# A change to a kernel

A Trainium2 kernel in Tile. Each change is traced through the code before it is run; then its result is given, and at the end why.

## The inputs

From the reference program:

~~~python
D_MODEL = 1024
BATCH = 1
SEQ = 256
DEPTH = 1
MOBA_HEADS = 8
MOBA_HEAD_DIM = 64
MOBA_WIDTH = MOBA_HEADS * MOBA_HEAD_DIM
MOBA_ROT_DIM = MOBA_HEAD_DIM // 4
MOBA_BLOCK = 256
MOBA_TOPK = 3
MOBA_Q_CHUNK = 128
MLA_HEADS = 8
MLA_NOPE = 64
MLA_ROPE = 32
MLA_V = 64
MLA_Q_LORA = 384
MLA_KV_LORA = 256
MLA_WIDTH = MLA_HEADS * MLA_V
MLA_Q_BLOCK = 128
ROPE_THETA = 500000.0
D_FF = 4 * D_MODEL
EPS = 1e-6
IN_WIDTH = 3 * MOBA_WIDTH + MLA_Q_LORA + MLA_KV_LORA + MLA_ROPE + 2 * D_MODEL
D_MIX = D_MODEL
D_A = D_MIX // 2
D_B = D_MIX - D_A
A_GROUPS = 8
A_GROUP_DIM = D_A // A_GROUPS
CHUNK = 128
B_HEADS = 8
HEAD_DIM = D_B // B_HEADS
DILATED_BRANCHES = ((128, 1), (512, 4), (2048, 16))
ROPE_THETA_2 = 10000.0
D_IN = 2 * D_A + 3 * D_B
N_KEYS = 128
N_EXPERTS = N_KEYS * N_KEYS
PEER_HEADS = 8
PEER_TOPK = 16
D_KEY = 256
PEER_TOKEN_BLOCK = 128
_drawn_inputs = setup_inputs
def setup_inputs(seed=0):
    out = dict(first_inputs(seed))
    for name, value in second_inputs(seed + 1).items():
        if name != "x":
            out[name + "_2"] = value
    return out
def setup_inputs(seed=0):
    import zlib
    import numpy as np
    out = dict(_drawn_inputs(seed))
    spreads = {}
    factors = {'b_gate': 8.0,
     'norm1_g_2': 3.334,
     'ln_v_g_2': 18.437,
     'ln_v_b_2': 17.411,
     'b_spatial_2': 18.636,
     'out_norm_a_g_2': 20.526,
     'out_norm_b_g_2': 18.256,
     'norm2_g_2': 14.881,
     'final_norm_g_2': 8.361}
    for name, (base, spread) in spreads.items():
        noise = np.random.default_rng([zlib.crc32(name.encode()), seed]).standard_normal(out[name].shape)
        drawn = base * np.exp(spread * noise) if base else spread * noise
        out[name] = __import__('jax').numpy.asarray(drawn.astype(out[name].dtype))
    for name, factor in factors.items():
        out[name] = (out[name] * factor).astype(out[name].dtype)
    return out
~~~

## The kernel

This version passes the check below. Parts that the changes do not touch are left out, as marked.

~~~python
from contextlib import ExitStack
import numpy as np
import concourse.bass as bass
import concourse.tile as tile
from concourse import mybir
from concourse._compat import with_exitstack
F32 = mybir.dt.float32
F32R = mybir.dt.float32r
I32 = mybir.dt.int32
U32 = mybir.dt.uint32
AF = mybir.ActivationFunctionType
OP = mybir.AluOpType
# ... lines 13 to 15 left out
P = 128
S = 256
TB = 2
D = 1024
KB = 8
EPS = 1e-6
NEG = -1.0e30
LOW = -3.0e38
NE = 16384
# ... lines 25 to 32 stand in the diff
C_I50 = C_FREQ + 24
C_TOK = C_I50 + 50
C_N = C_TOK + 2
STAIR = [(0, 0, 1, 16), (16, 1, 1, 8), (24, 2, 1, 5), (29, 3, 1, 4), (33, 4, 1, 3), (36, 5, 3, 2), (42, 8, 8, 1)]
NCAND = 50
# ... lines 38 to 44 stand in the diff
    for tb in range(TB):
        i = tb * P + np.arange(P)[:, None]
        j = np.arange(S)[None, :]
        n = (np.abs(i - j) <= 64).astype(np.float64) + ((i - j) % 4 == 0) + ((i - j) % 16 == 0)
        c[:, C_DIL + tb * S:C_DIL + (tb + 1) * S] = np.where(n > 0, 8.0 * np.log(np.maximum(n, 1.0)), NEG)
    inv = np.float32(1.0) / (np.float32(10000.0) ** (np.arange(0, 64, 2, dtype=np.float32) / np.float32(64)))
    for tb in range(TB):
        ang = (tb * P + np.arange(P, dtype=np.float32))[:, None] * inv[None, :]
        c[:, C_R2 + tb * 64:C_R2 + tb * 64 + 32] = np.cos(ang)
        c[:, C_R2 + tb * 64 + 32:C_R2 + tb * 64 + 64] = np.sin(ang)
    for o, r in ((0, 16), (8, 32)):
        f = np.float32(500000.0) ** (-np.arange(r // 2, dtype=np.float32) * np.float32(2.0 / r))
        c[:, C_FREQ + o:C_FREQ + o + r // 2] = f
    c[:, C_I50:C_I50 + NCAND] = np.arange(NCAND)
    c[:, C_TOK] = np.arange(P)
    c[:, C_TOK + 1] = P + np.arange(P)
    return c
@with_exitstack
def block_kernel(ctx: ExitStack, tc: tile.TileContext, a, out, dbg=None):
    nc = tc.nc
    vec, act, pe, pool = nc.vector, nc.scalar, nc.tensor, nc.gpsimd
    const = ctx.enter_context(tc.tile_pool(name="const", bufs=1))
    ring = ctx.enter_context(tc.tile_pool(name="ring", bufs=1))
    small = ctx.enter_context(tc.tile_pool(name="small", bufs=4))
    hp = ctx.enter_context(tc.tile_pool(name="hp", bufs=1))
    ps = ctx.enter_context(tc.tile_pool(name="ps", bufs=1, space=PSUM))
    dram = ctx.enter_context(tc.tile_pool(name="dram", bufs=1, space=DRAM))
    xres = dram.tile([P, TB, D], F32, name="xres")
    gd = dram.tile([NE * S, 1], F32, name="gd")
    def dump(name, t):
# ... lines 75 to 85 stand in the diff
        for n in pieces:
# ... lines 87 to 93 stand in the diff
    def mm3(p, xh, xl, yh, yl, first, last):
        pe.matmul(p, xh, yh, start=first, stop=False)
        pe.matmul(p, xh, yl, start=False, stop=False)
        pe.matmul(p, xl, yh, start=False, stop=last)
    def split(p, h, l):
        act.activation(h, p, AF.Copy)
        vec.tensor_tensor(l, p, h.bitcast(F32), op=OP.subtract)
    def acc(shape):
        return ps.tile(shape, F32, name="acc", bufs=4)
    def mid(shape):
# ... lines 104 to 131 stand in the diff
        g = pl.tile([P, n], F32, name=tag, bufs=2 if tag == "gain" else 1)
        ap = a[name]
        act.dma_start(out=g[:, :n], in_=bass.AP(tensor=ap.tensor, offset=ap.offset, ap=[[0, P], [1, n]]))
        return g[:, :n]
    def transpose_split(src, nk, dsth, dstl):
        for k0 in range(0, nk, 4):
            n = min(4, nk - k0)
            p = tps([P, 4, P])
            for k in range(n):
                pe.transpose(p[:, k, :], src[:, (k0 + k) * P:(k0 + k + 1) * P], ident)
# ... lines 142 to 155 stand in the diff
            vec.tensor_tensor(x[:, c], x[:, c], y[:, c], op=OP.add)
    def project(xh, xl, nk, blocks):
        got = []
        for name, u0, units, w, emit in blocks:
            ws = []
            for n, pieces in enumerate(units):
                for (h, l), c in zip(weights(name, u0 + n, pieces), pieces):
                    ws += [(h[:, j:j + w], l[:, j:j + w]) for j in range(0, c, w)]
            got.append((ws, w, emit))
        for tb in range(TB):
            for ws, w, emit in got:
                p = acc([P, 512])
                for k in range(nk):
                    mm3(p[:, :w], xh[:, tb, k, :], xl[:, tb, k, :], *ws[k], k == 0, k == nk - 1)
                emit(tb, p[:, :w])
    def rows_product(xh, xl, name, done):
        ws = [w for u in range(4) for w in weights(name, u)]
        for tb in range(TB):
            pp = [acc([P, 512]) for b in range(2)]
            for k in range(KB):
                for b in range(2):
# ... lines 177 to 194 stand in the diff
        x1, x2 = src[:, :, :half], src[:, :, half:]
        for d, y1, y2, op in ((dst[:, :, :half], x1, x2, OP.subtract), (dst[:, :, half:], x2, x1, OP.add)):
            t = wk.tile([P, 2, 8, 32], F32, name="rope_t", bufs=2)
            ta, tb_ = t[:, 0, :nh, :half], t[:, 1, :nh, :half]
            vec.tensor_tensor(ta, y1, c, op=OP.mult)
            vec.tensor_tensor(tb_, y2, s, op=OP.mult)
            vec.tensor_tensor(d, ta, tb_, op=op)
    def attention(wk, qT, kT, v, nkt, mask, scale, dst, tb):
        nk = nkt * P
        hg = 512 // nk
        po = acc([P, 512])
        sums = small.tile([P, 8], F32, name="at_sum")
        for gi in range(8 // hg):
            heads = [2 * hg * (gi // 2) + gi % 2 + 2 * n for n in range(hg)]
            p = mid([P, hg, nk])
            for n, h in enumerate(heads):
# ... lines 211 to 217 stand in the diff
            vec.tensor_scalar(m[:, :hg], m[:, :hg], -scale, None, op0=OP.mult)
            for n, h in enumerate(heads):
                act.activation(s[:, n, :], s[:, n, :], AF.Exp, bias=m[:, n:n + 1], scale=scale,
                               accum_out=sums[:, h:h + 1])
            pt = tps([P, 4, P])
            for n in range(hg):
                for kt in range(nkt):
                    pe.transpose(pt[:, n * nkt + kt, :], s[:, n, kt * P:(kt + 1) * P], ident)
            st = wk.tile([P, 4, P], F32, name="at_t", bufs=2)
            act.activation(st, pt, AF.Copy)
            for n, h in enumerate(heads):
# ... lines 229 to 231 left out
        rs = small.tile([P, 8], F32, name="at_r")
        vec.reciprocal(rs, sums)
        vec.tensor_tensor(dst.rearrange("p (h d) -> p h d", h=8), po.rearrange("p (h d) -> p h d", h=8),
                          rs.unsqueeze(2).to_broadcast([P, 8, 64]), op=OP.mult)
    def heads_T(src, nblk, width, dst):
        p = tps([P, 4, P])
        for b in range(nblk):
            pe.transpose(p[:width, b, :], src[:, b * width:(b + 1) * width], ident)
        act.activation(dst[:width], p[:width, :nblk, :], AF.Copy)
    def pair(t):
        return lambda h, tb: t[64 * (h % 2):64 * (h % 2) + 64, tb, h // 2, :]
    def gelu(dst, p, wk):
        c = float(np.sqrt(2.0 / np.pi))
        y = wk.tile([P, 512], F32, name="ge_y", bufs=1)
        x = wk.tile([P, 512], F32, name="ge_x", bufs=1)
        act.activation(y, p, AF.Square)
        act.activation(x, p, AF.Copy)
        vec.tensor_scalar(y, y, 0.044715, 1.0, op0=OP.mult, op1=OP.add)
        vec.tensor_tensor(y, y, x, op=OP.mult)
        act.activation(y, y, AF.Tanh, scale=c)
        vec.tensor_scalar(y, y, 0.5, 0.5, op0=OP.mult, op1=OP.add)
        vec.tensor_tensor(dst, y, x, op=OP.mult)
# ... lines 254 to 299 stand in the diff
    ckl = wk.tile([P, TB, 4, P], F32R, name="obl")
    krr = [wk.tile([P, 1, 32], F32, name=f"krr{tb}") for tb in range(TB)]
    qaT = wk.tile([P, TB, 4, P], F32, name="qaT")
    kaT = wk.tile([P, TB, 4, P], F32, name="kaT")
    va = wk.tile([P, TB, 512], F32, name="va")
# ... lines 305 to 307 left out
    def cnat(p):
        c = wk.tile([P, 512], F32, name="cnat", bufs=2)
        if p is not None:
            act.activation(c[:, :p.shape[1]], p, AF.Copy)
# ... lines 312 to 315 left out
    def emit_ckv(tb, p):
        c = cnat(p)
        rope(krr[tb], c[:, 256:288].rearrange("p (h d) -> p h d", h=1), rcos[:, tb, 8:24], rsin[:, tb, 8:24], 1, 16, wk)
        norm_parts(wk, c[:, :256], 256, gkv, ckh[:, tb], ckl[:, tb])
    def emit_rot(dst):
        def emit(tb, p):
            c = cnat(p)
            rope(c.rearrange("p (h d) -> p h d", h=8)[:, :, :16], p.rearrange("p (h d) -> p h d", h=8)[:, :, :16],
                 rcos[:, tb, 0:8], rsin[:, tb, 0:8], 8, 8, wk)
            heads_T(c, 4, P, dst[:, tb])
        return emit
    def emit_va(tb, p):
        act.activation(va[:, tb, :], p, AF.Copy)
    def emit_uq(b):
        def emit(tb, p):
            c = cnat(p)
            rope(c[:, :384].rearrange("p (h d) -> p h d", h=4)[:, :, 64:],
                 p.rearrange("p (h d) -> p h d", h=4)[:, :, 64:], rcos[:, tb, 8:24], rsin[:, tb, 8:24], 4, 16, wk)
            heads_T(c[:, :384], 4, 96, qbT[:, tb, 4 * b:4 * b + 4, :])
        return emit
    def emit_ukv(b):
        def emit(tb, p):
            pv = p.rearrange("p (h d) -> p h d", h=4)
            c = cnat(None)
            cv = c[:, :384].rearrange("p (h d) -> p h d", h=4)
            act.activation(cv[:, :, :64], pv[:, :, :64], AF.Copy)
            vec.tensor_copy(cv[:, :, 64:], krr[tb].to_broadcast([P, 4, 32]))
            vec.tensor_copy(vb[:, tb, b * 256:(b + 1) * 256].rearrange("p (h d) -> p h d", h=4), pv[:, :, 64:])
            heads_T(c[:, :384], 4, 96, kbT[:, tb, 4 * b:4 * b + 4, :])
# ... lines 345 to 350 stand in the diff
    for b in range(2):
        project(ckh, ckl, 2, [("w_ukv", b, [(1024,)], 512, emit_ukv(b))])
        project(cqh, cql, 3, [("w_uq", b, [(768, 384)], 384, emit_uq(b))])
    oah = wk.tile([P, TB, 4, P], F32R, name="oah")
    oal = wk.tile([P, TB, 4, P], F32R, name="oal")
    obh = wk.tile([P, TB, 4, P], F32R, name="obh")
    obl = wk.tile([P, TB, 4, P], F32R, name="obl")
    caus = [cst[:, C_CAUS + 128:C_CAUS + 256], cst[:, C_CAUS:C_CAUS + 256]]
    gates = wk.tile([P, 16, S], F32, name="gates")
    for tb in range(TB):
# ... lines 361 to 363 left out
    for tb in range(TB):
        o = wk.tile([P, 512], F32, name="onat", bufs=2)
        attention(wk, lambda h, t: qbT[:96, t, h, :], lambda h, t: kbT[:96, t, h, :],
                  lambda kt, h: vb[:, kt, h * 64:(h + 1) * 64], tb + 1, caus[tb], 96.0 ** -0.5, o, tb)
        transpose_split(o, 4, obh[:, tb], obl[:, tb])
    def gate_done(u, p):
# ... lines 370 to 376 stand in the diff
        for n in range(2):
            n8 = 2 * u + n
            pp = [mid([P, S]), mid([P, S])]
            for p, oh, ol, base in ((pp[0], oah, oal, 0), (pp[1], obh, obl, 4)):
                for k in range(4):
                    h, l = (w[:, (base + k) * P:(base + k + 1) * P] for w in ws[n])
                    mm3(p, h, l, oh[:, :, k, :], ol[:, :, k, :], k == 0, k == 3)
            ma = wk.tile([P, S], F32, name="ma", bufs=2)
            mb = wk.tile([P, S], F32, name="mb", bufs=2)
            vec.scalar_tensor_tensor(ma, gates[:, n8, :], 1.0, pp[0], op0=OP.add, op1=OP.mult)
            vec.scalar_tensor_tensor(mb, gates[:, 8 + n8, :], 1.0, pp[1], op0=OP.add, op1=OP.mult)
            vec.tensor_tensor(ma, ma, mb, op=OP.add)
            mv = ma.rearrange("p (b t) -> p b t", b=TB)
            act.activation(mh[:, :, n8, :], mv, AF.Copy, scale=0.5)
            vec.scalar_tensor_tensor(ml[:, :, n8, :], mv, 0.5, mh[:, :, n8, :].bitcast(F32), op0=OP.mult, op1=OP.subtract)
    b1.close()
    b1 = ExitStack()
    wk = b1.enter_context(tc.tile_pool(name="wkm", bufs=1))
    extra.append(wk)
    hh, hl = parts(wk)
    gpm = gain_row(wk, "g_post_mix", D)
    gpr = gain_row(wk, "g_pre_mlp", D)
    def mixed(tb, pp):
        residual(wk, x[tb], pp, gpm)
        norm_parts(wk, x[tb], D, gpr, hh[:, tb], hl[:, tb])
    rows_product(mh, ml, "w_out", mixed)
# ... lines 403 to 414 stand in the diff
        act.activation(r, p, AF.Relu)
        vec.tensor_tensor(r, r, r, op=OP.mult)
        mf[u] = (wk.tile([P, 2, S], F32R, name="mfh", bufs=5), wk.tile([P, 2, S], F32R, name="mfl", bufs=5))
        split(r, *mf[u])
    def down(us, pp, done=None):
        ws = {u: weights("w_down", u) for u in us}
        for tt in ([[0], [1]] if len(us) > 1 else [[0, 1]]):
            for u in us:
                for n in range(2):
                    for tb in tt:
                        t = slice(tb * P, (tb + 1) * P)
                        for b in range(2):
                            c = slice(b * 512, (b + 1) * 512)
                            mm3(pp[tb][b], mf[u][0][:, n, t], mf[u][1][:, n, t], ws[u][n][0][:, c], ws[u][n][1][:, c],
                                u + n == 0, u == 15 and n == 1)
            if done:
                done(tt[0], pp[tt[0]])
    hn, hnl = parts()
# ... lines 433 to 444 stand in the diff
            down([u], pp)
    down(range(16 - LAST, 16), pp, mlp_done)
    dump("x2", x)
    extra.clear()
    b1.close()
    hh, hl = hn, hnl
    b2 = ExitStack()
    wk = b2.enter_context(tc.tile_pool(name="wk2", bufs=1))
    extra.append(wk)
# ... lines 454 to 460 left out
    bsp = const.tile([P, 8], F32, name="bsp")
    act.dma_start(out=bsp, in_=a["b_spatial"])
    skey = const.tile([P, 2, P], F32, name="skey")
    act.dma_start(out=skey, in_=a["sub_keys"])
    lng = gain_row(wk, "ln_v_g", 512, tag="lng")
    lnb = gain_row(wk, "ln_v_b", 512, tag="lnb")
    ong = gain_row(xp, "out_norm_g", D)
    gn2 = gain_row(xp, "norm2_g", D)
    def emit_rot2(dst):
        def emit(tb, p):
            c = wk.tile([P, 512], F32, name="cnat", bufs=2)
            o = C_R2 + tb * 64
            rope(c.rearrange("p (h d) -> p h d", h=8), p.rearrange("p (h d) -> p h d", h=8), cst[:, o:o + 32],
                 cst[:, o + 32:o + 64], 8, 32, wk)
            heads_T(c, 4, P, dst[:, tb])
        return emit
    def emit_vd(tb, p):
        act.activation(vd[:, tb, :], p, AF.Copy)
    def emit_ua(tb, p):
        gelu(ua[:, tb, :], p, wk)
    def emit_v(tb, p):
        c = wk.tile([P, 512], F32, name="cnat", bufs=2)
        gelu(c, p, wk)
        st = small.tile([P, 6], F32, name="bn6")
# ... lines 485 to 499 stand in the diff
    project(hh, hl, KB, [("w_in_2", 4, whole, 512, emit_rot2(qT)), ("w_in_2", 6, whole, 512, emit_rot2(kT))])
    project(hh, hl, KB, [("w_in_2", 8, whole, 512, emit_vd)])
    for tb in range(TB):
        o = wk.tile([P, 512], F32, name="onat", bufs=2)
        attention(wk, pair(qT), pair(kT), lambda kt, h: vd[:, kt, h * 64:(h + 1) * 64], 2,
                  cst[:, C_DIL + tb * S:C_DIL + (tb + 1) * S], 0.125, o, tb)
        half_norm(o, tb, 1)
    project(hh, hl, KB, [("w_in_2", 2, whole, 512, emit_v)])
    project(hh, hl, KB, [("w_in_2", 0, whole, 512, emit_ua)])
    for tb in range(TB):
        p = acc([P, 8, 64])
# ... lines 511 to 513 left out
        vec.tensor_tensor(o.rearrange("p (g c) -> p g c", g=8), p, bsp.unsqueeze(2).to_broadcast([P, 8, 64]), op=OP.add)
        vec.tensor_tensor(o, o, ua[:, tb, :], op=OP.mult)
        half_norm(o, tb, 0)
    def mixer_done(tb, pp):
        for b in range(2):
            c = slice(b * 512, (b + 1) * 512)
            vec.tensor_tensor(x[tb][:, c], x[tb][:, c], pp[b], op=OP.add)
        act.dma_start(out=xres[:, tb, :], in_=x[tb])
        norm_parts(wk, x[tb], D, gn2, xnh[:, tb], xnl[:, tb])
    rows_product(mxh, mxl, "w_out_2", mixer_done)
    dump("x3", x)
    extra.clear()
# ... lines 526 to 529 left out
    pq = pqs.enter_context(tc.tile_pool(name="pq", bufs=1))
    scattered = []
    HG = 2
    def best16(vals, idx, src, n):
        w = pq.tile([P, P], F32, name="tk_w", bufs=2)
        vec.max(vals[:, 0:8], src)
        vec.max_index(idx[:, 0:8], vals[:, 0:8], src)
        vec.match_replace(w[:, :n], vals[:, 0:8], src, LOW)
# ... lines 538 to 558 stand in the diff
        vec.tensor_scalar(hf[:, :, 0, :], hi[:, :, 0, :], 128.0, None, op0=OP.mult)
        vec.tensor_copy(hf[:, :, 1, :], hi[:, :, 1, :])
        cand = pq.tile([P, HG, NCAND], F32, name="cand")
        ecand = pq.tile([P, HG, NCAND], F32, name="ecand")
        for dst, src in ((cand, hv), (ecand, hf)):
            for o, i0, r, c in STAIR:
                vec.tensor_tensor(dst[:, :, o:o + r * c].rearrange("p h (r c) -> p h r c", c=c),
                                  src[:, :, 0, i0:i0 + r].unsqueeze(3).to_broadcast([P, HG, r, c]),
                                  src[:, :, 1, 0:c].unsqueeze(2).to_broadcast([P, HG, r, c]), op=OP.add)
            yield
        sc = pq.tile([P, HG, 16], F32, name="sc16")
        pos = pq.tile([P, HG, 16], U32, name="pos")
        posf = pq.tile([P, HG, 16], F32, name="posf")
        ef = pq.tile([P, HG, 16], F32, name="ef")
        junk = pq.tile([P, NCAND], F32, name="ejunk")
        i50 = cst[:, C_I50:C_I50 + NCAND]
        for h in range(HG):
            best16(sc[:, h, :], pos[:, h, :], cand[:, h, :], NCAND)
            yield
        vec.tensor_copy(posf, pos)
        for h in range(HG):
            for k in range(16):
                vec.scalar_tensor_tensor(junk, i50, posf[:, h, k:k + 1], ecand[:, h, :], op0=OP.is_equal,
# ... lines 582 to 590 stand in the diff
        vec.tensor_reduce(gs, gw, axis=AX.X, op=OP.add)
        vec.reciprocal(gs, gs)
        vec.tensor_tensor(gw, gw, gs.unsqueeze(2).to_broadcast([P, HG, 16]), op=OP.mult)
        halves[g, tb] = (lin, gw)
        yield
    def scatter(g):
        for h in range(HG):
            for tb in range(TB):
                lin, gw = halves[g, tb]
                for k in range(16):
                    d = pool.indirect_dma_start(
                        out=gd, out_offset=bass.IndirectOffsetOnAxis(ap=lin[:, h, k:k + 1], axis=0),
                        in_=gw[:, h, k:k + 1], in_offset=None, compute_op=OP.add)
                    key = (tb, g * HG + h)
                    for other, o in scattered:
                        if other == key or other[0] != tb:
                            tc.declare_no_dep(d.ins, o.ins, reason="other rows of the table")
                    scattered.append((key, d))
    def routing(groups):
        for g in groups:
# ... lines 611 to 628 stand in the diff
        for _ in range(2):
            next(later, None)
    for _ in later:
        pass
    pqs.close()
    pv = ctx.enter_context(tc.tile_pool(name="pv", bufs=1))
    gtab = {}
    po = [[acc([P, 512]) for b in range(2)] for tb in range(TB)]
    def v_units(us, done=None):
        ws, wt = {}, {}
        for u in us:
            if u % 2 == 0:
                gtab[u // 2] = pv.tile([P, 4, S], F32, name="gtab", bufs=2)
                pool.dma_start(out=gtab[u // 2], in_=gd[u * 256 * S:(u + 2) * 256 * S].rearrange(
                    "(c p t) o -> p c (t o)", p=P, t=S))
            w = acts.pop(u)
            vec.tensor_tensor(w, w, gtab[u // 2][:, 2 * (u % 2):2 * (u % 2) + 2, :], op=OP.mult)
            wt[u] = (pv.tile([P, 2, S], F32R, name="ah", bufs=3), pv.tile([P, 2, S], F32R, name="al", bufs=3))
            split(w, *wt[u])
            ws[u] = weights("expert_v", u)
        for tt in ([[0], [1]] if len(us) > 1 else [[0, 1]]):
            for u in us:
                for n in range(2):
                    for tb in tt:
                        t = slice(tb * P, (tb + 1) * P)
                        for b in range(2):
                            c = slice(b * 512, (b + 1) * 512)
                            mm3(po[tb][b], wt[u][0][:, n, t], wt[u][1][:, n, t], ws[u][n][0][:, c], ws[u][n][1][:, c],
                                u + n == 0, u == NU - 1 and n == 1)
            if done:
                done(tt[0])
    fin = []
    def finish(tb):
        if not fin:
            fin.extend([hp.tile([P, TB, D], F32, name="hh"), hp.tile([P, D], F32, name="hl"),
                        gain_row(pv, "final_norm_g", D, tag="gfin")])
            act.dma_start(out=fin[0], in_=xres)
        y, z, gfin = fin[0][:, tb, :], fin[1], fin[2]
# ... lines 667 to 673 stand in the diff
            nc.sync.dma_start(out=out[tb * P:(tb + 1) * P, c], in_=y[:, c])
    for u in range(NU - 2):
        v_units([u])
        if u + NACT < NU:
            u_unit(u + NACT)
    v_units([NU - 2, NU - 1], finish)
def _cols(w, blocks, group):
    k = w.shape[0] // P
    r = w.reshape(k, P, w.shape[1])
    us = []
    for n0, n in blocks:
        for g in range(0, k, group):
            us.append(r[g:g + group, :, n0:n0 + n].transpose(1, 0, 2).reshape(P, group * n))
    return np.ascontiguousarray(np.stack(us))
def _station(w):
    k, n = w.shape[0] // P, w.shape[1] // (2 * P)
    return np.ascontiguousarray(w.reshape(k, P, n, 2, P).transpose(2, 1, 3, 0, 4).reshape(n, P, 2 * k * P))
def _rows(w):
    k = w.shape[0] // (2 * P)
# ... lines 693 to 699 stand in the diff
    a["b_spatial"] = np.ascontiguousarray(i["b_spatial_2"][0].T)
    a["sub_keys"] = np.ascontiguousarray(i["sub_keys_2"][0].transpose(2, 0, 1))
    a["w_spatial"] = np.ascontiguousarray(i["w_spatial_2"][0].transpose(2, 0, 1))
    for n in ("g_pre_mix", "g_q_norm", "g_kv_norm", "g_post_mix", "g_pre_mlp", "g_post_mlp"):
        a[n] = i[n].reshape(1, -1)
    for n in ("norm1_g", "ln_v_g", "ln_v_b", "norm2_g", "final_norm_g"):
        a[n] = i[n + "_2"].reshape(1, -1)
    a["out_norm_g"] = np.concatenate([i["out_norm_a_g_2"].reshape(1, -1), i["out_norm_b_g_2"].reshape(1, -1)], axis=1)
    w = i["w_in"][0]
    for n0, n in W1_BLOCKS:
        a[f"w_in_n{n0}"] = _cols(w, [(n0, n)], 4)
    a["w_gate"] = _station(w[:, 2208:])
    a["w_uq"] = _cols(i["w_uq"][0], [(0, 384), (384, 384)], 3)
# ... lines 713 to 723 stand in the diff
    return a
def kernel(**inputs):
    import concourse.bacc as bacc
    from concourse.bass_utils import run_bass_kernel_spmd
    nc = bacc.Bacc("TRN2", target_bir_lowering=False, num_devices=1)
    arrays, aps = {}, {}
    for n, v in layout(inputs).items():
        arrays[f"in_{n}_dram"] = v
        aps[n] = nc.dram_tensor(f"in_{n}_dram", v.shape, mybir.dt.from_np(v.dtype), kind="ExternalInput").ap()
    out = nc.dram_tensor("out_0_dram", (S, D), F32, kind="ExternalOutput").ap()
# ... lines 734 to 736 left out
    return r.results[0]["out_0_dram"].reshape(1, S, D)
~~~

## The check

Each version is built for the chip and then run in the instruction-level simulator with its race detector on. The run must end, and the outputs must be finite and agree with the reference within bounds. A version can fail by a data race, a semaphore race, a deadlock, NaN or inf, wrong values, a read of memory that it has not written, or a refusal by the build. The simulator fills memory that was never written with NaN and refuses most reads of bytes that still belong to an earlier tile. Tile gives a tile its slot at its first write; tiles of one tag take their slots in the order in which the code first writes them, while other ready work may be reordered; a deadlock over slots is found when the kernel is built. The race detector takes semaphore waits and drains, with what follows from them, as order. Queue order serves between TensorE's matmuls and transposes, except in the row-tile case below; on another engine it does not order a compute instruction's write after an earlier compute instruction's read, whatever the distance. It also counts as data races, when nothing orders them, two engines on one PSUM bank and 32-partition quadrant, reads included; two matmuls from different row tiles of one tiling mode into one bank and quadrant; and two Pool instructions in which different Q7 cores both read or both write the same 16 partitions, the cores being counted from each operand's start partition. A wait on an engine's compute instruction covers its earlier compute instructions. Most reads of SBUF or PSUM bytes last written under another tensor's name are refused, padding included.

## Change 1, to the kernel above

~~~diff
--- before.py
+++ after.py
@@ -25,8 +25,7 @@
 NCHUNK = NE // P
 NACT = 50
 UCOLS = 2048
-C_ID = 0
-C_CAUS = C_ID + 128
+C_CAUS = 0
 C_DIL = C_CAUS + 256
 C_R2 = C_DIL + 512
 C_FREQ = C_R2 + 128
@@ -38,7 +37,6 @@
 W1_BLOCKS = [(1536, 384), (1920, 288), (0, 512), (512, 512), (1024, 512)]
 def constants():
     c = np.zeros((P, C_N), np.float32)
-    c[:, C_ID:C_ID + 128] = np.eye(P)
     q = np.arange(P)[:, None]
     k = np.arange(P)[None, :]
     c[:, C_CAUS + 128:C_CAUS + 256] = np.where(k <= q, 0.0, NEG)
@@ -75,11 +73,12 @@
         if dbg and name in dbg:
             for tb in range(TB):
                 act.dma_start(out=dbg[name][:, tb, :], in_=t[tb])
-    extra = []
-    turn = [0]
+    extra, last_raw = [], [None]
+    turn = [0, 0]
+    helpers = [[vec, vec, pool]]
     def weights(name, u, pieces=(1024, 1024)):
         raw = ring.tile([P, UCOLS], F32, name="raw", bufs=3)
-        nc.sync.dma_start(out=raw[:, :sum(pieces)], in_=a[name][u])
+        last_raw[0] = nc.sync.dma_start(out=raw[:, :sum(pieces)], in_=a[name][u])
         turn[0] += 1
         pl = (extra + [ring])[turn[0] % (1 + len(extra))]
         got, c0 = [], 0
@@ -87,7 +86,9 @@
             h = pl.tile([P, 1024], F32R, name="wh", bufs=4)
             l = pl.tile([P, 1024], F32R, name="wl", bufs=4)
             act.activation(h[:, :n], raw[:, c0:c0 + n], AF.Copy)
-            vec.tensor_tensor(l[:, :n], raw[:, c0:c0 + n], h[:, :n].bitcast(F32), op=OP.subtract)
+            turn[1] += 1
+            eng = helpers[0][turn[1] % len(helpers[0])]
+            eng.tensor_tensor(l[:, :n], raw[:, c0:c0 + n], h[:, :n].bitcast(F32), op=OP.subtract)
             got.append((h, l))
             c0 += n
         return got
@@ -104,28 +105,26 @@
         return ps.tile(shape, F32, name="mid", bufs=2)
     def tps(shape):
         return ps.tile(shape, F32, name="tps", bufs=2)
-    def rsqrt_mean(ssq, n):
-        x = small.tile([P, 1], F32, name="rs_x")
-        vec.tensor_scalar(x, ssq, 1.0 / n, EPS, op0=OP.mult, op1=OP.add)
-        i = small.tile([P, 1], I32, name="rs_i")
-        vec.tensor_single_scalar(i, x.bitcast(I32), 1, op=OP.logical_shift_right)
-        y = small.tile([P, 1], F32, name="rs_y")
-        vec.tensor_scalar(y.bitcast(I32), i, -1.0, float(0x5F3759DF), op0=OP.mult, op1=OP.add)
-        t = small.tile([P, 1], F32, name="rs_t")
-        for _ in range(3):
-            vec.scalar_tensor_tensor(t, y, x, y, op0=OP.mult, op1=OP.mult)
-            vec.tensor_scalar(t, t, -0.5, 1.5, op0=OP.mult, op1=OP.add)
-            vec.tensor_tensor(y, y, t, op=OP.mult)
-        return y
-    def sumsq(srcs, junk):
+    def rsqrt(s0, s1=0.0):
+        x, x2, y, t, z = (small.tile([P, 1], F32, name=f"rs_{n}") for n in ("x", "x2", "y", "t", "z"))
+        c = 0.375 * 0.375
+        pool.tensor_scalar(x, s0, EPS, s1, op0=OP.add, op1=OP.add)
+        pool.tensor_scalar(y.bitcast(I32), x.bitcast(I32), -0.5, float(0x5F3759DF), op0=OP.mult, op1=OP.add)
+        pool.tensor_scalar(t, y, x, y, op0=OP.mult, op1=OP.mult)
+        pool.tensor_scalar(t, t, -10.0 / 3.0, t, op0=OP.add, op1=OP.mult)
+        pool.tensor_scalar(y, t, 5.0, y, op0=OP.add, op1=OP.mult)
+        pool.tensor_scalar(x2, x, c, None, op0=OP.mult)
+        pool.tensor_scalar(t, y, x2, y, op0=OP.mult, op1=OP.mult)
+        pool.tensor_scalar(z, y, c, None, op0=OP.mult)
+        pool.tensor_scalar(t, t, -10.0 / 3.0, t, op0=OP.add, op1=OP.mult)
+        pool.tensor_scalar(z, t, 5.0, z, op0=OP.add, op1=OP.mult)
+        return z
+    def rstd(srcs, junk, n):
         s = small.tile([P, 2], F32, name="ssq")
-        for n, src in enumerate(srcs):
-            act.activation(junk[:, n * 512:n * 512 + src.shape[1]], src, AF.Square, accum_out=s[:, n:n + 1])
-        if len(srcs) == 1:
-            return s[:, 0:1]
-        t = small.tile([P, 1], F32, name="ssq1")
-        vec.tensor_tensor(t, s[:, 0:1], s[:, 1:2], op=OP.add)
-        return t
+        for i, src in enumerate(srcs):
+            act.activation(junk[:, i * 512:i * 512 + src.shape[1]], src, AF.Square, scale=float(n) ** -0.5,
+                           accum_out=s[:, i:i + 1])
+        return rsqrt(s[:, 0:1], s[:, 1:2] if len(srcs) > 1 else 0.0)
     def parts(pl=hp):
         return (pl.tile([P, TB, KB, P], F32R, name="hh"), pl.tile([P, TB, KB, P], F32R, name="hl"))
     def gain_row(pl, name, n, tag="gain"):
@@ -142,14 +141,14 @@
             split(p[:, :n, :], dsth[:, k0:k0 + n, :], dstl[:, k0:k0 + n, :])
     def norm_parts(wk, src, n, gain, dsth, dstl):
         y = wk.tile([P, D], F32, name="ny", bufs=2)
-        r = rsqrt_mean(sumsq([src[:, c:min(c + 512, n)] for c in range(0, n, 512)], y), n)
+        r = rstd([src[:, c:min(c + 512, n)] for c in range(0, n, 512)], y, n)
         for c in range(0, n, 512):
             e = min(c + 512, n)
             vec.scalar_tensor_tensor(y[:, c:e], src[:, c:e], r, gain[:, c:e], op0=OP.mult, op1=OP.mult)
             transpose_split(y[:, c:e], (e - c) // P, dsth[:, c // P:e // P, :], dstl[:, c // P:e // P, :])
     def residual(wk, x, pp, gain):
         y = wk.tile([P, D], F32, name="ny", bufs=2)
-        r = rsqrt_mean(sumsq(pp, y), D)
+        r = rstd(pp, y, D)
         for b in range(2):
             c = slice(b * 512, (b + 1) * 512)
             vec.scalar_tensor_tensor(y[:, c], pp[b], r, gain[:, c], op0=OP.mult, op1=OP.mult)
@@ -177,18 +176,14 @@
                     c = slice(b * 512, (b + 1) * 512)
                     mm3(pp[b], xh[:, tb, k, :], xl[:, tb, k, :], ws[k][0][:, c], ws[k][1][:, c], k == 0, k == KB - 1)
             done(tb, pp)
-    def station(name, us, xh, xl, tiles, done):
-        ws = [weights(name, u) for u in us]
-        tt = [t([P, 2, S]) for t in tiles]
-        for t in (range(TB) if len(us) > 1 else [slice(0, TB)]):
-            c = slice(t * P, (t + 1) * P) if len(us) > 1 else slice(0, S)
-            for w, p in zip(ws, tt):
-                for n in range(2):
-                    for k in range(KB):
-                        h, l = (x[:, k * P:(k + 1) * P] for x in w[n])
-                        mm3(p[:, n, c], h, l, xh[:, t, k, :], xl[:, t, k, :], k == 0, k == KB - 1)
-        for u, p in zip(us, tt):
-            done(u, p)
+    def station(name, u, xh, xl, tile_, done):
+        w = weights(name, u)
+        p = tile_([P, 2, S])
+        for n in range(2):
+            for k in range(KB):
+                h, l = (y[:, k * P:(k + 1) * P] for y in w[n])
+                mm3(p[:, n, :], h, l, xh[:, :, k, :], xl[:, :, k, :], k == 0, k == KB - 1)
+        done(u, p)
     def rope(dst, src, cos, sin, nh, half, wk):
         c = cos.unsqueeze(1).to_broadcast([P, nh, half])
         s = sin.unsqueeze(1).to_broadcast([P, nh, half])
@@ -211,7 +206,7 @@
                 q = qT(h, tb)
                 for kt in range(nkt):
                     pe.matmul(p[:, n, kt * P:(kt + 1) * P], q, kT(h, kt), start=True, stop=True)
-            s = wk.tile([P, hg, nk], F32, name="at_s", bufs=2)
+            s = wk.tile([P, hg, nk], F32, name="at_s", bufs=3)
             vec.tensor_tensor(s, p, mask.unsqueeze(1).to_broadcast([P, hg, nk]), op=OP.add)
             m = small.tile([P, 4], F32, name="at_m")
             vec.tensor_reduce(m[:, :hg], s, axis=AX.X, op=OP.max)
@@ -254,46 +249,24 @@
     p1 = ExitStack()
     xp = p1.enter_context(tc.tile_pool(name="xp", bufs=1))
     x = [xp.tile([P, D], F32, name=f"x{tb}") for tb in range(TB)]
-    act.dma_start(out=x[0], in_=a["x"][0])
+    nc.sync.dma_start(out=x[0], in_=a["x"][0])
     g_pre = gain_row(xp, "g_pre_mix", D)
-    cst = const.tile([P, C_N], F32, name="cst")
-    act.dma_start(out=cst, in_=a["consts"])
-    ident = cst[:, C_ID:C_ID + 128]
-    act.dma_start(out=x[1], in_=a["x"][1])
-    post = const.tile([P, TB], I32, name="post")
-    act.dma_start(out=post, in_=a["positions"])
-    bgate = const.tile([P, 16], F32, name="bgate")
-    act.dma_start(out=bgate, in_=a["b_gate"])
+    ident = const.tile([P, P], F32, name="ident")
+    act.dma_start(out=ident, in_=a["ident"])
+    nc.sync.dma_start(out=x[1], in_=a["x"][1])
     b1 = ExitStack()
     wk = b1.enter_context(tc.tile_pool(name="wk1", bufs=1))
     hh, hl = parts()
     for tb in range(TB):
         norm_parts(wk, x[tb], D, g_pre, hh[:, tb], hl[:, tb])
+    cst = const.tile([P, C_N], F32, name="cst")
+    act.dma_start(out=cst, in_=a["consts"])
+    post = const.tile([P, TB], I32, name="post")
+    act.dma_start(out=post, in_=a["positions"])
+    bgate = const.tile([P, 16], F32, name="bgate")
+    act.dma_start(out=bgate, in_=a["b_gate"])
     gq = gain_row(wk, "g_q_norm", 384, tag="gq")
     gkv = gain_row(wk, "g_kv_norm", 256, tag="gkv")
-    posf = const.tile([P, TB], F32, name="posf")
-    vec.tensor_copy(posf, post)
-    rsin = const.tile([P, TB, 24], F32, name="rsin")
-    rcos = const.tile([P, TB, 24], F32, name="rcos")
-    ang = const.tile([P, TB, 24], F32, name="ang")
-    trn = const.tile([P, TB, 24], F32, name="trn")
-    hpi = const.tile([P, 1], F32, name="hpi")
-    vec.memset(hpi, float(np.pi / 2))
-    for tb in range(TB):
-        vec.tensor_scalar(ang[:, tb, :], cst[:, C_FREQ:C_FREQ + 24], posf[:, tb:tb + 1], None, op0=OP.mult)
-    vec.tensor_scalar(trn, ang, float(1.0 / (2.0 * np.pi)), 12582912.0, op0=OP.mult, op1=OP.add)
-    vec.tensor_scalar(trn, trn, -12582912.0, None, op0=OP.add)
-    rest = 2.0 * np.pi
-    for bits in (8, 9, 9, 24):
-        e = 2.0 ** (np.floor(np.log2(abs(rest))) - bits + 1)
-        c = float(np.float32(np.round(rest / e) * e))
-        rest -= c
-        vec.scalar_tensor_tensor(ang, trn, -c, ang, op0=OP.mult, op1=OP.add)
-    vec.tensor_scalar(ang, ang, 3.1415925, -3.1415925, op0=OP.min, op1=OP.max)
-    act.activation(rsin, ang, AF.Sin)
-    act.activation(ang, ang, AF.Abs)
-    act.activation(rcos, ang, AF.Sin, scale=-1.0, bias=hpi)
-    vec.tensor_scalar(bgate, bgate, 0.5, None, op0=OP.mult)
     cqh = wk.tile([P, TB, 4, P], F32R, name="oah")
     cql = wk.tile([P, TB, 4, P], F32R, name="oal")
     ckh = wk.tile([P, TB, 4, P], F32R, name="obh")
@@ -345,6 +318,29 @@
         return emit
     whole = [(1024, 1024)] * 2
     project(hh, hl, KB, [(f"w_in_n{W1_BLOCKS[0][0]}", 0, [(768, 768)] * 2, 384, emit_cq)])
+    posf = const.tile([P, TB], F32, name="posf")
+    vec.tensor_copy(posf, post)
+    rsin = const.tile([P, TB, 24], F32, name="rsin")
+    rcos = const.tile([P, TB, 24], F32, name="rcos")
+    ang = const.tile([P, TB, 24], F32, name="ang")
+    trn = const.tile([P, TB, 24], F32, name="trn")
+    hpi = const.tile([P, 1], F32, name="hpi")
+    vec.memset(hpi, float(np.pi / 2))
+    for tb in range(TB):
+        vec.tensor_scalar(ang[:, tb, :], cst[:, C_FREQ:C_FREQ + 24], posf[:, tb:tb + 1], None, op0=OP.mult)
+    vec.tensor_scalar(trn, ang, float(1.0 / (2.0 * np.pi)), 12582912.0, op0=OP.mult, op1=OP.add)
+    vec.tensor_scalar(trn, trn, -12582912.0, None, op0=OP.add)
+    rest = 2.0 * np.pi
+    for bits in (8, 9, 9, 24):
+        e = 2.0 ** (np.floor(np.log2(abs(rest))) - bits + 1)
+        c = float(np.float32(np.round(rest / e) * e))
+        rest -= c
+        vec.scalar_tensor_tensor(ang, trn, -c, ang, op0=OP.mult, op1=OP.add)
+    vec.tensor_scalar(ang, ang, 3.1415925, -3.1415925, op0=OP.min, op1=OP.max)
+    act.activation(rsin, ang, AF.Sin)
+    act.activation(ang, ang, AF.Abs)
+    act.activation(rcos, ang, AF.Sin, scale=-1.0, bias=hpi)
+    vec.tensor_scalar(bgate, bgate, 0.5, None, op0=OP.mult)
     project(hh, hl, KB, [(f"w_in_n{W1_BLOCKS[1][0]}", 0, [(576, 576)] * 2, 288, emit_ckv)])
     for b, emit in ((2, emit_rot(qaT)), (3, emit_rot(kaT)), (4, emit_va)):
         project(hh, hl, KB, [(f"w_in_n{W1_BLOCKS[b][0]}", 0, whole, 512, emit)])
@@ -370,7 +366,7 @@
         for n in range(2):
             act.activation(gates[:, 2 * u + n, :], p[:, n, :], AF.Tanh, scale=0.5, bias=bgate[:, 2 * u + n:2 * u + n + 1])
     for u in range(8):
-        station("w_gate", [u], hh, hl, [acc], gate_done)
+        station("w_gate", u, hh, hl, acc, gate_done)
     mh, ml = parts()
     for u in range(4):
         ws = weights("w_branch", u)
@@ -403,12 +399,15 @@
     dump("x1", x)
     gpo = gain_row(xp, "g_post_mlp", D)
     g_n1 = gain_row(xp, "norm1_g", D)
-    NZ = 64
+    NZ = 32
     gz = gd.rearrange("(n p f) o -> n p (f o)", p=P, n=NZ)
-    for n in range(NZ):
-        zero = wk.tile([P, NE * S // (P * NZ)], F32, name="zero", bufs=2)
-        pool.memset(zero, 0.0)
-        pool.dma_start(out=gz[n], in_=zero)
+    zero = wk.tile([P, NE * S // (P * NZ)], F32, name="zero")
+    vec.memset(zero, 0.0)
+    def zeros(n0, n1):
+        for n in range(n0, n1):
+            d = nc.sync.dma_start(out=gz[n], in_=zero)
+            tc.add_manual_dep(last_raw[0].ins, d.ins.name, mybir.DependencyInfo(
+                mybir.DependencyClass.NoSync, mybir.DependencyReason.DATA), reason="after the weights")
     mf = {}
     def up_done(u, p):
         r = wk.tile([P, 2, S], F32, name="mr", bufs=2)
@@ -433,12 +432,26 @@
     def mlp_done(tb, pp):
         residual(wk, x[tb], pp, gpo)
         norm_parts(wk, x[tb], D, g_n1, hn[:, tb], hnl[:, tb])
-    station("w_up", [0, 1, 2, 3], hh, hl, [mid, mid, acc, acc], up_done)
+    def up_first(b):
+        mf[2 * b], mf[2 * b + 1] = ([wk.tile([P, 2, S], F32R, name=n, bufs=5) for n in ("mfh", "mfl")] for _ in range(2))
+        def emit(tb, p):
+            t = slice(tb * P, (tb + 1) * P)
+            r = wk.tile([P, 2, S], F32, name="mr", bufs=2).rearrange("p a b -> p (a b)")
+            act.activation(r, p, AF.Relu)
+            vec.tensor_tensor(r, r, r, op=OP.mult)
+            q = tps([P, 4, P])
+            for k in range(4):
+                pe.transpose(q[:, k, :], r[:, k * P:(k + 1) * P], ident)
+            for n in range(2):
+                split(q[:, 2 * n:2 * n + 2, :], mf[2 * b + n][0][:, :, t], mf[2 * b + n][1][:, :, t])
+        return emit
+    project(hh, hl, KB, [("w_up_n", 2 * b, whole, 512, up_first(b)) for b in range(2)])
     pp = None
     LAST = 4
     for u in range(16):
         if u >= 3 and u + 1 < 16:
-            station("w_up", [u + 1], hh, hl, [mid], up_done)
+            station("w_up", u - 3, hh, hl, mid, lambda v, p: up_done(v + 4, p))
+        zeros(2 * u, 2 * u + 2)
         if pp is None:
             pp = [[acc([P, 512]) for b in range(2)] for tb in range(TB)]
         if u < 16 - LAST:
@@ -485,15 +498,15 @@
         mv = small.tile([P, 2], F32, name="bn2")
         vec.bn_stats(st, c)
         vec.bn_aggr(mv, st)
-        r = rsqrt_mean(mv[:, 1:2], 1)
+        r = rsqrt(mv[:, 1:2])
         vec.tensor_scalar(c, c, mv[:, 0:1], r, op0=OP.subtract, op1=OP.mult)
         vec.tensor_tensor(c, c, lng, op=OP.mult)
         vec.tensor_tensor(vn[:, tb, :], c, lnb, op=OP.add)
     mxh, mxl = parts(wk)
     xnh, xnl = parts()
     def half_norm(src, tb, b):
-        y = wk.tile([P, 512], F32, name="hy", bufs=2)
-        r = rsqrt_mean(sumsq([src], y), 512)
+        y = wk.tile([P, D], F32, name="ny", bufs=2)[:, :512]
+        r = rstd([src], y, 512)
         c = slice(b * 512, (b + 1) * 512)
         vec.scalar_tensor_tensor(y, src, r, ong[:, c], op0=OP.mult, op1=OP.mult)
         transpose_split(y, 4, mxh[:, tb, 4 * b:4 * b + 4, :], mxl[:, tb, 4 * b:4 * b + 4, :])
@@ -538,21 +551,35 @@
         vec.max(vals[:, 8:16], w[:, :n])
         vec.max_index(idx[:, 8:16], vals[:, 8:16], w[:, :n])
     halves = {}
-    def query_done(h, p):
+    def scores(h, tb, q):
+        p = tps([P, 2, P])
+        for n in range(2):
+            pe.matmul(p[:, n, :], q[:, n, :], skey[:, n, :], start=True, stop=True)
+        s = pq.tile([P, 2, P], F32, name="sc", bufs=2)
+        act.activation(s, p, AF.Copy)
+        if (h // HG, tb) not in halves:
+            halves[h // HG, tb] = (pq.tile([P, HG, 2, 16], F32, name=f"hv{h // HG}{tb}"),
+                                   pq.tile([P, HG, 2, 16], U32, name=f"hi{h // HG}{tb}"))
+        hv, hi = halves[h // HG, tb]
+        for n in range(2):
+            best16(hv[:, h % HG, n, :], hi[:, h % HG, n, :], s[:, n, :], P)
+    def query_first(b):
+        def emit(tb, p):
+            y = pq.tile([P, 512], F32, name="qn", bufs=2)
+            act.activation(y, p, AF.Copy)
+            t = tps([P, 4, P])
+            for k in range(4):
+                pe.transpose(t[:, k, :], y[:, k * P:(k + 1) * P], ident)
+            q = pq.tile([P, 4, P], F32, name="q", bufs=2)
+            act.activation(q, t, AF.Copy)
+            for n in range(2):
+                scores(2 * b + n, tb, q[:, 2 * n:2 * n + 2, :])
+        return emit
+    def query_done(u, p):
         q = pq.tile([P, 2, S], F32, name="q", bufs=2)
         act.activation(q, p, AF.Copy)
         for tb in range(TB):
-            p = tps([P, 2, P])
-            for n in range(2):
-                pe.matmul(p[:, n, :], q[:, n, tb * P:(tb + 1) * P], skey[:, n, :], start=True, stop=True)
-            s = pq.tile([P, 2, P], F32, name="sc", bufs=2)
-            act.activation(s, p, AF.Copy)
-            if h % HG == 0:
-                halves[h // HG, tb] = (pq.tile([P, HG, 2, 16], F32, name=f"hv{h // HG}{tb}"),
-                                       pq.tile([P, HG, 2, 16], U32, name=f"hi{h // HG}{tb}"))
-            hv, hi = halves[h // HG, tb]
-            for n in range(2):
-                best16(hv[:, h % HG, n, :], hi[:, h % HG, n, :], s[:, n, :], P)
+            scores(u + 4, tb, q[:, :, tb * P:(tb + 1) * P])
     def pairs(g, tb):
         hv, hi = halves[g, tb]
         hf = pq.tile([P, HG, 2, 16], F32, name="hf")
@@ -582,9 +609,9 @@
                                          op1=OP.mult, accum_out=ef[:, h, k:k + 1])
                 if k % 8 == 7:
                     yield
-        lin = pq.tile([P, HG, 16], U32, name="lin", bufs=4)
+        lin = pq.tile([P, HG, 16], U32, name="lin", bufs=8)
         vec.tensor_scalar(lin, ef, float(S), cst[:, C_TOK + tb:C_TOK + tb + 1], op0=OP.mult, op1=OP.add)
-        gw = pq.tile([P, HG, 16], F32, name="gw", bufs=4)
+        gw = pq.tile([P, HG, 16], F32, name="gw", bufs=8)
         vec.tensor_tensor(gw, sc, sc[:, :, 0:1].to_broadcast([P, HG, 16]), op=OP.subtract)
         act.activation(gw, gw, AF.Exp)
         gs = pq.tile([P, HG], F32, name="gs")
@@ -611,18 +638,20 @@
             for tb in range(TB):
                 yield from pairs(g, tb)
             scatter(g)
-    station("w_query", [0, 1], xnh, xnl, [acc, acc], query_done)
-    for _ in routing([0]):
-        pass
-    for h in range(2, 8):
-        station("w_query", [h], xnh, xnl, [mid], query_done)
-    later = routing([1, 2, 3])
+    helpers[0] = [pool]
+    project(xnh, xnl, KB, [("w_query_n", 2 * b, whole, 512, query_first(b)) for b in range(2)])
+    later = routing(range(4))
+    for u in range(4):
+        station("w_query", u, xnh, xnl, mid, query_done)
+        for _ in range(4):
+            next(later, None)
+    helpers[0] = [vec]
     acts = {}
     def u_done(u, p):
         acts[u] = pk.tile([P, 2, S], F32, name="acts", bufs=NACT)
         act.activation(acts[u], p, AF.Gelu_apprx_tanh)
     def u_unit(u):
-        station("expert_u", [u], xnh, xnl, [mid], u_done)
+        station("expert_u", u, xnh, xnl, mid, u_done)
     NU = NCHUNK // 2
     for u in range(NACT):
         u_unit(u)
@@ -667,7 +696,7 @@
         for b in range(2):
             c = slice(b * 512, (b + 1) * 512)
             vec.tensor_tensor(y[:, c], y[:, c], po[tb][b], op=OP.add)
-        r = rsqrt_mean(sumsq([y[:, :512], y[:, 512:]], z), D)
+        r = rstd([y[:, :512], y[:, 512:]], z, D)
         for b in range(2):
             c = slice(b * 512, (b + 1) * 512)
             vec.scalar_tensor_tensor(y[:, c], y[:, c], r, gfin[:, c], op0=OP.mult, op1=OP.mult)
@@ -693,7 +722,7 @@
     return np.ascontiguousarray(w.reshape(k, 2, P, w.shape[1]).transpose(0, 2, 1, 3).reshape(k, P, -1))
 def layout(i):
     i = {k: np.asarray(v) for k, v in i.items()}
-    a = {"consts": constants()}
+    a = {"consts": constants(), "ident": np.eye(P, dtype=np.float32)}
     a["x"] = i["x"].reshape(TB, P, D)
     a["positions"] = np.ascontiguousarray(i["positions"].reshape(TB, P).T)
     a["b_gate"] = np.ascontiguousarray(i["b_gate"].reshape(16, P).T)
@@ -713,11 +742,13 @@
     a["w_ukv"] = _cols(i["w_ukv"][0], [(0, 512), (512, 512)], 2)
     a["w_branch"] = _station(np.concatenate([i["w_branch_a"][0], i["w_branch_b"][0]], axis=0))
     a["w_out"] = _rows(i["w_out"][0])
-    a["w_up"] = _station(i["w_up"][0])
+    a["w_up_n"] = _cols(i["w_up"][0], [(0, 512), (512, 512)], 4)
+    a["w_up"] = _station(i["w_up"][0][:, 1024:])
     a["w_down"] = _rows(i["w_down"][0])
     a["w_in_2"] = _cols(i["w_in_2"][0], [(512 * b, 512) for b in range(5)], 4)
     a["w_out_2"] = _rows(i["w_out_2"][0])
-    a["w_query"] = _station(i["w_query_2"][0])
+    a["w_query_n"] = _cols(i["w_query_2"][0], [(0, 512), (512, 512)], 4)
+    a["w_query"] = _station(i["w_query_2"][0][:, 1024:])
     u = i["expert_u_2"][0].reshape(NCHUNK // 2, 2, P, KB, P)
     a["expert_u"] = np.ascontiguousarray(u.transpose(0, 4, 1, 3, 2).reshape(NCHUNK // 2, P, UCOLS))
     a["expert_v"] = _rows(i["expert_v_2"][0])
~~~

### Trace

1. Hunks in order.
 - Constants: `C_ID` goes, `C_CAUS = 0`, and the identity becomes its own tile `ident`.
 - `weights`: keeps `last_raw`, and the `l` subtract goes to an engine from `helpers` (`[vec, vec, pool]`).
 - `rsqrt` on Pool, and `rstd` with the 1/n folded into Square.
 - `station`: one unit, tile `tile_`.
 - `at_s` bufs 2 to 3.
 - Loads reordered; the rotary tables move behind the first `project`.
 - Zeroing of `gd`: 32 DMAs on sync, one `zero` tile.
 - `up_first`: the first four MLP units go through `project` and transposes.
 - `half_norm`: tag `ny`.
 - Query: `query_first` through a two-block `project`; `scores`; `lin`/`gw` bufs 8; new routing interleave.
 - `layout`: `w_up_n`, `w_up`, `w_query_n`, `w_query`.

2. Constants. Every printed use of `cst` goes through a C_ name, so the shift by 128 is consistent. `ident` is written by `act.dma_start(out=ident, in_=a["ident"])` before `norm_parts`, and `layout` supplies `np.eye`. `rcos` and `rsin` are read by `emit_ckv` and later emitters; they are now made after the `emit_cq` project and before the `emit_ckv` one. The body of `emit_cq` is left out. `bgate` is halved before `gate_done`.

3. Is the `rsqrt` arithmetic right? The seed is magic − 0.5·bits. With t = x·y², the two steps give y·(t² − 10t/3 + 5) = (8/3)·y·(15/8 − 10t/8 + 3t²/8), which is 8/3 times the third-order update. The second round uses x2 = x·0.375², so t comes back to true scale, and z = y·0.375² cancels both factors of 8/3. A seed error of about 3.4% falls to about 1e-4 and then below fp32 rounding. `rstd` gives Square scale n^-0.5, so the two accumulators sum to the mean. For bn, `rsqrt(mv[:, 1:2])` adds EPS and 0.0. The numbers hold.

4. Is Pool legal here? All operands of `rsqrt` are SBUF `small` tiles, and `raw`, `h`, `l` in `weights` are SBUF too; the Trainium skill's GPSIMD page forbids PSUM. Each core handles its own 16 partitions in these operations. Dependencies between Pool and Vector are tile dependencies that get semaphores.

5. Zeroing. 16384·256/(128·32) = 1024 floats, matching `gz` with n=32. `zeros(2u, 2u+2)` for u=0 covers 0..1, u=8 covers 16..17, u=15 covers 30..31: all 32. `zero` takes 4 KiB, as two 2 KiB buffers did. The scatter into `gd` follows as a tracked write. The manual edge joins two sync instructions, the earlier weight load and the later zero DMA; no return path is visible.

6. MLP first units. `_cols` over two 512-column blocks, group 4, yields units 0..3; `up_first(b)` reads 2b and 2b+1. `project` gathers four units, eight `wh` tiles, before its matmuls. `extra` is `[wk]`, so `pl` alternates wkm and ring: four tiles per pool against `bufs=4`. It fits exactly. `q[:, 2n:2n+2]` holds features 512b+256n onwards, which is unit 2b+n. `mfh` live: units 0..3, then unit 4 at u=3 fills slot five; unit 5 at u=4 follows `down([0])`. `w_up` has 3072/256 = 12 units, indices 0 (u=3) to 11 (u=14). Correct.

7. Query weights. The call is `project(xnh, xnl, KB, [("w_query_n", 2 * b, whole, 512, query_first(b)) for b in range(2)])`. Again four units of two pieces, eight `wh` and eight `wl`, all used in both token blocks. Which pools serve them? `pl = (extra + [ring])[turn[0] % (1 + len(extra))]`, and `extra.clear()` stands just before, after `dump("x3", x)`. Lines 526 to 529 are left out. The printed code needs `pk`, `pqs` and the ends of `b2` and `p1` from somewhere, and no printed `extra.append` follows the clear, nor is `pq` appended beside its creation. On the printed lines `extra` is empty, so only ring serves: four `wh` slots. The replaced call used two units, four tiles, exactly that.

8. Can four slots carry it? Block 0, units 0 and 1, fills `wh` slots 0..3 with K-tiles 0..7. The fifth `wh` tile, first of block 1, needs block 0's first tile released. That tile's last readers are the matmuls of (tb=0, block 0) and (tb=1, block 0). Code order of the products is (0,b0), (0,b1), (1,b0), (1,b1), each with `p = acc([P, 512])`.

9. Could the scheduler run (1,b0) early to free the slots? Four `acc` banks are free, and no data ties (1,b0) to (0,b1). However, tiles of one tag are first written in code order, so the `acc` of (1,b0) may not be written before the `acc` of (0,b1). The first matmul of (0,b1) reads block 1's first `wh`, which waits for the release by (1,b0). The cycle is: `wh` #5 → release of `wh` #1 → (1,b0) matmul k=0 → first write of `acc` #3 → first write of `acc` #2 → (0,b1) matmul k=0 → `wh` #5. Nothing breaks it; `wl` repeats it.

10. Other two-block use: the `w_in_2` call with units 4 and 6 runs while `extra` is `[wk]`, so eight slots exist and it closes.

11. Remainder. `scores` allocates `halves` once per (h // HG, tb); in `query_first(b)` heads 2b, 2b+1 give group b. `query_done` uses u+4, groups 2 and 3. At u=0 and u=1 `later` takes up to eight steps; `pairs` has more yields than four per half, and steps 0..7 stay in group 0, whose scores exist. `lin` with 8 buffers covers 4 groups × 2 halves. SBUF growth: `at_s` +2 KiB, `qn` +4 KiB, `lin`/`gw` +1 KiB, while `hy` goes; the total cannot be formed.

12. Weighing. The arithmetic, indices and the MLP path hold. The query `project` asks for eight held weight tiles from a pool showing four, and in-order first writes of `acc` close the cycle on every schedule. It would be met at build. The only doubt is whether unseen lines 526 to 529 refill `extra`. The forecast is a slot deadlock.

Verdict before the run: it deadlocks (chance of passing: 14 in 100).

### Result

The version deadlocked.

~~~text
DeadlockException: Deadlock detected!
Tile wh_5129 (needed by I-5131, InstActivation from kernel.py::88) is waiting for a slot of tag 'wh' (without tag= or offset=, a tile's tag is its name) of pool 'ring' (bufs=4); all of that tag's slots are held by wh_5109, wh_5113, wh_5119, wh_5123.
Tile raw_5562 (needed by I-5563, InstDMACopy from kernel.py::81) is waiting for a slot of tag 'raw' (without tag= or offset=, a tile's tag is its name) of pool 'ring' (bufs=3); all of that tag's slots are held by raw_5127, raw_5137, raw_5427.
Tile hh_13655 (needed by I-13659, InstDMACopy from kernel.py::694) is waiting for a slot of tag 'hh' (without tag= or offset=, a tile's tag is its name) of pool 'hp' (bufs=1); all of that tag's slots are held by hh_4063.
If the tiles on a line above must be live at the same time, raise bufs= for their tag or give some of them another tag.
  line 765, in kernel: with tile.TileContext(nc) as tc:
~~~

## Trying a fix

Steps 7 to 9 found it. `wh_5129` is the fifth `wh` of the query `project`, and the four slots of `ring` are held by block 0's tiles. The `raw` and `hh` lines are later waits. Each block needs its own `project` call, whose four weight tiles fit.

~~~diff
--- before.py
+++ after.py
@@ -640,5 +640,6 @@
             scatter(g)
     helpers[0] = [pool]
-    project(xnh, xnl, KB, [("w_query_n", 2 * b, whole, 512, query_first(b)) for b in range(2)])
+    for b in range(2):
+        project(xnh, xnl, KB, [("w_query_n", 2 * b, whole, 512, query_first(b))])
     later = routing(range(4))
     for u in range(4):
~~~

Each call now holds four `wh` and four `wl` tiles, and both token blocks' products come before the next block's first weight tile, so the slots are released without a cycle. Heads still reach `scores` in pairs, and groups 0 and 1 are complete before `routing` starts. No space is added. What remains is a fault behind the deadlock: a race or value error in the Pool arithmetic. A pass is likelier than not. Chance of passing: 77 in 100.

The patched version passed the check.

The pass confirms that one-block calls break the slot cycle, and that no second fault lay behind it for this check; the patched version was not run on a chip. The patch cures the fault for the check. It gives up taking both query blocks' products in one pass over the token blocks. That the holders are block 0's tiles, and that the `raw` and `hh` waits follow from them, is likely, not printed. No other printed call needs the mend.

## Why change 1 failed

The rule that decides is the stated one that tiles of one tag are first written in code order: it keeps (1,b0) behind (0,b1), whose first matmul needs a tile beyond the four slots. The `acc` link in that cycle is likely, since the message does not print `acc`. Before the change, `station("w_query", [0, 1], ...)` allocated only two units' tiles, four `wh` and four `wl`, before its products.

On a chip. The build stops while the instructions are being ordered, so no program exists and nothing reaches a chip.

The trace in hindsight. Steps 7 to 9 decided it, and they hold. Step 7 rested partly on left-out lines that might have refilled `extra`; the message all but settles that doubt, since the waiting tile and its four holders, numbered closely from 5109 to 5129, are all in pool 'ring', as they would not be if a second pool took every other unit. The order of the `acc` first writes in step 9 follows from the stated rule. The forecast's place, the build, also held. The patched version passed, so the arithmetic, indices and space that the trace could only weigh also satisfied the check.

To carry over. When a change gives a helper several blocks whose weight tiles are all allocated before the first use, count tiles per tag against `bufs` times the pools in rotation at that point, including after a line such as `extra.clear()`. Then check whether the loop order releases the first block before the next block's tiles are needed.
